# A change to a kernel

A Trainium2 kernel in Tile for eight cores. Each change is traced through the code before it is run; then its result is given, and at the end why.

## The inputs

From the reference program:

~~~python
D_MODEL = 1024
BATCH = 1
SEQ = 256
DEPTH = 2
N_MIXERS = 2
M_EXPAND = 2
M_D_INNER = M_EXPAND * D_MODEL
M_HEAD_DIM = 64
M_HEADS = M_D_INNER // M_HEAD_DIM
M_GROUPS = 8
M_HPG = M_HEADS // M_GROUPS
M_STATE = 128
M_CONV = 4
M_CHUNK = 128
M_CONV_DIM = M_D_INNER + 2 * M_GROUPS * M_STATE
M_IN_DIM = M_D_INNER + M_CONV_DIM + M_HEADS
M_NORM_GROUP = M_D_INNER // M_GROUPS
A_HEADS = D_MODEL // 128
A_HEAD_DIM = D_MODEL // A_HEADS // 2
A_V_DIM = 2 * A_HEAD_DIM
A_QK_DIM = A_HEADS * 2 * A_HEAD_DIM
A_QBLOCK = 128
FFN_DIM = ((8 * D_MODEL // 3 + 255) // 256) * 256
N_EXPERTS = 8
TOP_K = 2
EXPERT_DIM = 7 * D_MODEL // 2
MOE_BLOCK = 256
EPS = 1e-6
kernel_name = "hybrid_ssd_diffattn_moe_adaln"
~~~

## The kernel

This version passes the check below.

~~~python
import math
import concourse.bass as bass
from concourse import mybir
ALL = ("core_a", "core_b", "hbm")
BF = mybir.dt.bfloat16
F32 = mybir.dt.float32
I32 = mybir.dt.int32
ACT = mybir.ActivationFunctionType
ALU = mybir.AluOpType
AX = mybir.AxisListType
GROUPS = [list(range(8))]
EPS = 1e-6
LAMBDA_INIT = 0.8 - 0.6 * math.exp(-0.3)
NEG = -1e30
LNEXP = "natural_log_exp_and_others"
def input_shard_spec():
    return {
        "c": (None, ALL),
        "ada_w0": (ALL, None),
        "ada_w1": (ALL, None),
        "m_dt_bias": (ALL,),
        "m_a_log": (ALL,),
        "m_d_skip": (ALL,),
        "m_norm_g": (ALL,),
        "m_w_out": (ALL, None),
        "ffn_w_gate": (None, ALL),
        "ffn_w_up": (None, ALL),
        "ffn_w_down": (ALL, None),
        "a_w_o": (ALL, None),
        "moe_w_gate": (None, None, ALL),
        "moe_w_up": (None, None, ALL),
        "moe_w_down": (None, ALL, None),
    }
def kernel(tc, ins, outs):
    nc = tc.nc
    V, S, T, GP = nc.vector, nc.scalar, nc.tensor, nc.gpsimd
    out = outs[0]
    ins = {n: v[tuple(slice(None) for _ in v.shape)] for n, v in ins.items()}
    x = ins["x"][0]
    pid = nc.sync.partition_id()
    D = nc.sync.dma_start
    ES = 22528
    cst = tc.alloc_tile_pool(name="cst", bufs=1)
    ac = tc.alloc_tile_pool(name="ac", bufs=1)
    wk = tc.alloc_tile_pool(name="wk", bufs=1)
    moe = tc.alloc_tile_pool(name="moe", bufs=1)
    big = tc.alloc_tile_pool(name="big", bufs=1)
    ps = tc.alloc_tile_pool(name="ps", bufs=8, space=bass.MemoryType.PSUM)
    pools = [cst, ac, wk, moe, big, ps]
    def bump(pool, start):
        pos = [start]
        def alloc(shape, dt, name):
            n = 4 if dt in (F32, I32) else 2
            for d in shape[1:]:
                n *= d
            t = pool.tile(shape, dt, name=name, offset=pos[0])
            pos[0] += (n + 31) // 32 * 32
            return t
        alloc.pos = pos
        return alloc
    walloc = bump(big, 3 * ES)
    e1 = bump(moe, 0)
    e2 = bump(moe, 4160)
    e3 = bump(moe, 0)
    def wt(shape, nm):
        return walloc(shape, BF, nm)
    def bank(dt=F32):
        return ps.tile([128, 512 if dt == F32 else 1024], dt, name="bank", tag="bank")
    def mm(o, l, r, st, sp):
        T.matmul(o, lhsT=l, rhs=r, start=st, stop=sp)
    ET = mybir.EngineType
    reg = tc.manual_schedule(engines={ET.Activation, ET.PE, ET.DVE, ET.Pool, ET.SP})
    reg.__enter__()
    cT = cst.tile([128, 1], BF, name="cT")
    D(out=cT[:], in_=ins["c"].rearrange("o p -> p o"))
    ada0a = wt([128, 2048], "ada0a")
    xt_off = e1.pos[0]
    xt = e1([128, 2, 1024], BF, "xt")
    for i in range(2):
        D(out=xt[:, i, :], in_=x[128 * i:128 * i + 128, :])
    D(out=ada0a[:], in_=ins["ada_w0"][:, 0:2048])
    BR = (0, 64)
    brow = cst.tile([112, 128], BF, name="brow")
    D(out=brow[0:48, :], in_=ins["ada_b0"].rearrange("(a b) -> a b", b=128))
    win = ins["m_w_in"].rearrange("(k p) f -> p k f", p=128)
    w_bc = wt([128, 8, 256], "w_bc")
    w_x = wt([128, 8, 256], "w_x")
    w_z = wt([128, 8, 256], "w_z")
    prow = cst.tile([32, 128], BF, name="prow")
    V.memset(prow[:], 0.0)
    cw, cb = ins["m_conv_w"], ins["m_conv_b"]
    w_dt = cst.tile([128, 8, 4], BF, name="w_dt")
    D(out=w_dt[:], in_=win[:, :, bass.ds(pid * 4 + 6144, 4)])
    D(out=w_bc[:, :, 0:128], in_=win[:, :, bass.ds(pid * 128 + 4096, 128)])
    for b in range(2):
        D(out=prow[8 + 4 * b:12 + 4 * b, :], in_=cw[:, bass.ds(pid * 128 + 2048 + 1024 * b, 128)])
    D(out=prow[18:20, :], in_=cb[2048:4096].rearrange("(b r) -> b r", b=2)[:, bass.ds(pid * 128, 128)])
    D(out=w_bc[:, :, 128:256], in_=win[:, :, bass.ds(pid * 128 + 5120, 128)])
    D(out=prow[0:8, :], in_=cw[:, bass.ds(pid * 256, 256)].rearrange("t (j c) -> t j c", j=2))
    D(out=prow[16:18, :], in_=cb[bass.ds(pid * 256, 256)].rearrange("(j c) -> j c", j=2))
    D(out=w_x[:], in_=win[:, :, bass.ds(pid * 256 + 2048, 256)])
    hp = cst.tile([8, 2], BF, name="hp")
    for j, n in enumerate(("m_dt_bias", "m_a_log")):
        for h in range(2):
            D(out=hp[4 * h:4 * h + 4, j:j + 1], in_=ins[n].unsqueeze(1))
    D(out=w_z[:], in_=win[:, :, bass.ds(pid * 256, 256)])
    ada0b = wt([128, 4096], "ada0b")
    for q in range(2):
        D(out=ada0b[:, 2048 * q:2048 * q + 2048], in_=ins["ada_w0"][:, 2048 * q + 2048:2048 * q + 4096])
    dsk = cst.tile([128, 2], BF, name="dsk")
    w_mo = wt([128, 2, 1024], "w_mo")
    D(out=w_mo[:], in_=ins["m_w_out"].rearrange("(k p) f -> p k f", p=128))
    ada1 = wt([128, 6144], "ada1")
    for q in range(3):
        D(out=ada1[:, 2048 * q:2048 * q + 2048], in_=ins["ada_w1"][:, 2048 * q:2048 * q + 2048])
    for q in range(2):
        D(out=dsk[64 * q:64 * q + 64, :],
          in_=ins["m_d_skip"].rearrange("(j q) -> q j", q=2)[q:q + 1, :].to_broadcast([64, 2]))
    prow2 = cst.tile([32, 128], BF, name="prow2")
    V.memset(prow2[:], 0.0)
    D(out=prow2[0:2, :], in_=ins["m_norm_g"].rearrange("(a b) -> a b", b=128))
    D(out=prow2[2:3, :], in_=ins["a_subln_g"].unsqueeze(0))
    D(out=prow2[4:12, :], in_=ins["final_g"].rearrange("(a b) -> a b", b=128))
    D(out=brow[64:112, :], in_=ins["ada_b1"].rearrange("(a b) -> a b", b=128))
    xo = cst.tile([128, 2, 128], BF, name="xo")
    D(out=xo[:], in_=x.rearrange("(i p) d -> p i d", p=128)[:, :, bass.ds(pid * 128, 128)])
    w_fg = wt([128, 8, 352], "w_fg")
    w_fu = wt([128, 8, 352], "w_fu")
    for w, n in ((w_fg, "ffn_w_gate"), (w_fu, "ffn_w_up")):
        for h in range(4):
            D(out=w[:, 2 * h:2 * h + 2], in_=ins[n].rearrange("(k p) f -> p k f", p=128)[:, 2 * h:2 * h + 2])
    w_fd = wt([128, 3, 1024], "w_fd")
    for t in range(2):
        D(out=w_fd[:, t, :], in_=ins["ffn_w_down"][128 * t:128 * t + 128, :])
    D(out=w_fd[0:96, 2, :], in_=ins["ffn_w_down"][256:352, :])
    walloc.pos[0] = 5 * ES + 14336
    wqkv = ins["a_w_qkv"].rearrange("(k p) f -> p k f", p=128)
    w_qkv = wt([128, 3, 8, 128], "w_qkv")
    w_o = wt([128, 1024], "w_o")
    D(out=w_o[:], in_=ins["a_w_o"])
    wro = cst.tile([128, 8], BF, name="wro")
    D(out=wro[:], in_=ins["moe_w_router"][bass.ds(pid * 128, 128), :])
    lamv = cst.tile([128, 4, 64], BF, name="lamv")
    for j, n in enumerate(["a_lam_q1", "a_lam_k1", "a_lam_q2", "a_lam_k2"]):
        D(out=lamv[:, j, :], in_=ins[n].unsqueeze(0).to_broadcast([128, 64]))
    wes, wds = [], []
    for e in range(8):
        o = (e % 6) * ES
        wes.append(big.tile([128, 8, 896], BF, name=f"we{e}", offset=o))
        wds.append(big.tile([128, 4, 1024], BF, name=f"wd{e}", offset=o + 14336))
    def load_expert(e):
        mg = ins["moe_w_gate"][e].rearrange("(k p) f -> p k f", p=128)
        mu = ins["moe_w_up"][e].rearrange("(k p) f -> p k f", p=128)
        md = ins["moe_w_down"][e]
        n = 1 if e < 5 else 2
        for k in range(0, 8, n):
            D(out=wes[e][:, k:k + n, 0:448], in_=mg[:, k:k + n, :])
            D(out=wes[e][:, k:k + n, 448:896], in_=mu[:, k:k + n, :])
        n = 512 * n
        for t in range(3):
            for c in range(0, 1024, n):
                D(out=wds[e][:, t, c:c + n], in_=md[128 * t:128 * t + 128, c:c + n])
        GP.memset(wds[e][64:128, 3, :], 0.0)
        D(out=wds[e][0:64, 3, :], in_=md[384:448, :])
    ev0 = e1([128, 8, 16], F32, "evm0")
    mods_cc = tc.collective(replica_groups=GROUPS, shared_outs=[ev0[:]], sems=1)
    cc0 = mods_cc.__enter__()
    iob = cst.tile([128, 512], BF, name="iob")
    GP.iota(iob[:], pattern=[[1, 512]], base=-255, channel_multiplier=0, allow_small_or_imprecise_dtypes=True)
    ident = cst.tile([128, 128], BF, name="ident")
    V.memset(ident[:], 0.0)
    GP.affine_select(out=ident[:], in_=ident[:], compare_op=ALU.not_equal, fill=1.0, base=0,
                     pattern=[[-1, 128]], channel_multiplier=1)
    identf = cst.tile([128, 128], F32, name="identf")
    V.tensor_copy(identf[:], ident[:])
    ones = cst.tile([128, 128], BF, name="ones")
    V.memset(ones[:], 1.0)
    onesf = cst.tile([128, 128], F32, name="onesf")
    V.memset(onesf[:], 1.0)
    mneg = cst.tile([128, 128], BF, name="mneg")
    V.memset(mneg[:], 0.0)
    GP.affine_select(out=mneg[:], in_=mneg[:], compare_op=ALU.is_ge, fill=NEG, base=0,
                     pattern=[[1, 128]], channel_multiplier=-1)
    mcau = cst.tile([128, 128], BF, name="mcau")
    V.memset(mcau[:], 0.0)
    GP.affine_select(out=mcau[:], in_=mcau[:], compare_op=ALU.is_ge, fill=NEG, base=0,
                     pattern=[[-1, 128]], channel_multiplier=1)
    epst = cst.tile([128, 1], F32, name="epst")
    V.memset(epst[:], EPS)
    onet = cst.tile([128, 1], F32, name="onet")
    V.memset(onet[:], 1.0)
    sgn = cst.tile([8, 1], F32, name="sgn")
    V.memset(sgn[:], 1.0)
    V.memset(sgn[0:4, :], -1.0)
    A3 = e1([96, 256], BF, "A3")
    V.memset(A3[:], 0.0)
    on8s = e1([8, 256], F32, "on8s")
    V.memset(on8s[:], 1.0)
    selc = cst.tile([96, 8], BF, name="selc")
    GP.tensor_tensor(selc[:], ident[0:96, 0:8], ident[0:96, 32:40], ALU.add)
    GP.tensor_tensor(selc[:], selc[:], ident[0:96, 64:72], ALU.add)
    sel3 = e1([96, 4, 128], BF, "sel3")
    GP.tensor_copy(sel3[:], selc[:, 0:4].unsqueeze(2).to_broadcast([96, 4, 128]))
    nsel3 = e1([96, 4, 256], BF, "nsel3")
    GP.tensor_copy(nsel3[:], selc[:, 4:8].unsqueeze(2).to_broadcast([96, 4, 256]))
    selb = e1([32, 4, 256], BF, "selb")
    V.tensor_scalar(selb[:], ident[0:32, 16:20].unsqueeze(2).to_broadcast([32, 4, 256]), 0.5, None, op0=ALU.mult)
    ltri = cst.tile([128, 128], BF, name="ltri")
    GP.affine_select(out=ltri[:], in_=ones[:], compare_op=ALU.is_gt, fill=0.0, base=0,
                     pattern=[[1, 128]], channel_multiplier=-1)
    def fill(n):
        b = bank()
        for _ in range(n):
            mm(b[:], iob[:, 0:128], iob[:], True, True)
    fill(6)
    vid = nc.vector.partition_id()
    cs = cst.tile([128, 1], F32, name="cs")
    S.activation(cs[:], cT[:], ACT.Silu)
    nc.scalar.preload_act_table_set(LNEXP)
    chl = cst.tile([128, 2], BF, name="chl")
    V.tensor_copy(chl[:, 0:1], cs[:])
    V.tensor_tensor(chl[:, 1:2], cs[:], chl[:, 0:1], ALU.subtract)
    mods = cst.tile([128, 96], F32, name="mods")
    def adaln(wsrc, ncol, part):
        pm = bank()
        for j in range(ncol):
            mm(pm[:, 2 * j:2 * j + 2], wsrc(j), chl[:], True, True)
        V.tensor_reduce(out=part, in_=pm[:, 0:2 * ncol].rearrange("p (j t) -> p j t", t=2), axis=AX.X, op=ALU.add)
    def gather_mods(part, n, nm):
        ev = e1([128, 8, n], F32, nm)
        with tc.collective(replica_groups=GROUPS, shared_outs=[ev[:]], sems=1) as cc:
            (s,) = cc.sems
            inc = cc.remote_dma_broadcast_einops(ev[:], part, remote_sem=s, repeat="R p f -> S p R f")
            cc.wait_inc(s, inc, acquire=[ev[:]])
        return ev
    def sum_mods(ev, bias, dst):
        V.tensor_reduce(out=dst, in_=ev[:].rearrange("p r j -> p j r"), axis=AX.X, op=ALU.add)
        V.tensor_tensor(dst, dst, bias, ALU.add)
    ssx = cst.tile([128, 2, 2], F32, name="ssx")
    xr_off = e1.pos[0]
    xr = e1([128, 2, 1024], BF, "xr")
    h1 = e1([128, 8, 256], BF, "h1")
    for i in range(2):
        S.activation(xr[:, i, 0:512], xt[:, i, 0:512], ACT.Square, scale=1.0 / 32, accum_out=ssx[:, i, 0:1])
        V.scalar_tensor_tensor(xr[:, i, 512:1024], xt[:, i, 512:1024], 1.0 / 1024, xt[:, i, 512:1024],
                               op0=ALU.mult, op1=ALU.mult, accum_out=ssx[:, i, 1:2])
    def rstd(o, ms):
        S.activation(o, ms, ACT.Ln, bias=epst[0:o.shape[0], :])
        S.activation(o, o, ACT.Exp, scale=-0.5)
    rx = cst.tile([128, 2], F32, name="rx")
    V.tensor_tensor(rx[:], ssx[:, :, 0], ssx[:, :, 1], ALU.add)
    rstd(rx[:], rx[:])
    part0 = cst.tile([128, 16], F32, name="part0")
    adaln(lambda j: ada0a[:, 128 * j:128 * j + 128], 16, part0[:])
    inc0 = cc0.remote_dma_broadcast_einops(ev0[:], part0[:], remote_sem=cc0.sems[0], repeat="R p f -> S p R f")
    cc0.wait_inc(cc0.sems[0], inc0, acquire=[ev0[:]])
    mods_cc.__exit__(None, None, None)
    w_dt8 = cst.tile([128, 8, 8], BF, name="w_dt8")
    for h in range(2):
        GP.tensor_copy(w_dt8[:, :, 4 * h:4 * h + 4], w_dt[:])
    pb = bank(BF)
    bcol = cst.tile([128, 96], F32, name="bcol")
    def bias_cols(l):
        T.transpose(pb[:, 48 * l:48 * l + 48], brow[BR[l]:BR[l] + 48, :], ident[BR[l]:BR[l] + 48, BR[l]:BR[l] + 48])
        V.tensor_copy(bcol[:, 48 * l:48 * l + 48], pb[:, 48 * l:48 * l + 48])
        for m in (1, 4):
            sl = bcol[:, 48 * l + 8 * m:48 * l + 8 * m + 8]
            V.tensor_scalar(sl, sl, 1.0, None, op0=ALU.add)
    bias_cols(0)
    fill(2)
    pxs = [bank(BF) for _ in range(2)]
    for i in range(2):
        V.tensor_scalar(xr[:, i, :], xt[:, i, :], rx[:, i:i + 1], None, op0=ALU.mult)
        for k in range(8):
            T.transpose(pxs[k // 4][:, 256 * (k % 4) + 128 * i:256 * (k % 4) + 128 * i + 128],
                        xr[:, i, 128 * k:128 * k + 128], ident[:])
    fill(4)
    px = bank(BF)
    T.transpose(px[:, 0:32], prow[:], ident[0:32, 0:32])
    pcol = cst.tile([128, 32], F32, name="pcol")
    sum_mods(ev0, bcol[:, 0:16], mods[:, 0:16])
    V.tensor_copy(pcol[:], px[:, 0:32])
    for k in (0, 4, 1, 5, 2, 6, 3, 7):
        o = pxs[k // 4][:, 256 * (k % 4):256 * (k % 4) + 256]
        if k < 4:
            V.tensor_scalar(h1[:, k, :], o, mods[:, 8 + k:9 + k], mods[:, k:k + 1], op0=ALU.mult, op1=ALU.add)
        else:
            S.activation(h1[:, k, :], o, ACT.Identity, bias=mods[:, k:k + 1], scale=mods[:, 8 + k:9 + k])
    hpf = cst.tile([8, 2], F32, name="hpf")
    V.tensor_copy(hpf[:], hp[:])
    aneg = cst.tile([8, 1], F32, name="aneg")
    S.activation(aneg[:], hpf[:, 1:2], ACT.Exp)
    V.tensor_tensor(aneg[:], aneg[:], sgn[:], ALU.mult)
    pdt = bank()
    for n, k in enumerate((0, 4, 1, 5, 2, 6, 3, 7)):
        mm(pdt[0:8, 0:256], w_dt8[:, k, :], h1[:, k, :], n == 0, n == 7)
    pcs = e1([128, 4, 256], BF, "pcs")
    lhs = {0: lambda k: w_x[:, k, 0:128], 1: lambda k: w_x[:, k, 128:256],
           2: lambda k: w_bc[:, k, 0:128], 3: lambda k: w_bc[:, k, 128:256]}
    au = e1([8, 256], F32, "au")
    u = e1([8, 256], F32, "u")
    V.tensor_scalar(u[:], pdt[0:8, 0:256], hpf[:, 0:1], None, op0=ALU.add)
    V.scalar_tensor_tensor(au[:], u[:], -1.0, u[:], op0=ALU.mult, op1=ALU.min)
    dgc = e1([128, 4, 4, 128], BF, "dgc")
    for j in (2, 3, 0, 1):
        for t in range(4):
            c = 2 * t + j if j < 2 else 4 * j + t
            (GP if t < 2 else V).tensor_scalar(dgc[:, j, t, :], ident[:], pcol[:, c:c + 1], 0.5, op0=ALU.mult, op1=ALU.mult)
    S.activation(au[:], au[:], ACT.Exp)
    S.activation(au[:], au[:], ACT.Ln, bias=onet[0:8, :])
    dt8 = e1([8, 256], F32, "dt8")
    V.scalar_tensor_tensor(dt8[:], u[:], 0.0, au[:], op0=ALU.max, op1=ALU.add)
    dta = e1([8, 256], F32, "dta")
    V.tensor_scalar(dta[:], dt8[:], aneg[:], None, op0=ALU.mult)
    A8 = e1([8, 256], F32, "A8")
    V.tensor_tensor_scan(A8[:], on8s[:], dta[:], 0.0, op0=ALU.mult, op1=ALU.add)
    V.tensor_copy(A3[0:8, :], A8[:])
    r1 = e1([8, 256], F32, "r1")
    V.tensor_tensor(r1[:], A8[:], A3[0:8, :], ALU.subtract)
    mid = e1([8, 256], BF, "mid")
    V.tensor_copy(mid[:], r1[:])
    V.tensor_copy(A3[32:40, :], mid[:])
    V.tensor_tensor(A3[64:72, :], r1[:], mid[:], ALU.subtract)
    dskf = cst.tile([128, 2], F32, name="dskf")
    GP.tensor_copy(dskf[:], dsk[:])
    dgk = moe.tile([128, 2, 128], BF, name="dgk", offset=xt_off + 2048)
    for j in range(2):
        GP.tensor_scalar(dgk[:, j, :], ident[:], dskf[:, j:j + 1], None, op0=ALU.mult)
    w_mg = e1([128, 2, 1024], BF, "w_mg")
    cvo = e1([128, 4, 256], BF, "cvo")
    zs = e1([128, 2, 256], F32, "zs")
    def proj(j):
        pc = bank()
        for k in range(8):
            mm(pc[:, 0:256], lhs[j](k), h1[:, k, :], k == 0, k == 7)
        S.copy(pcs[:, j, :], pc[:, 0:256])
    def conv(j):
        pc = bank()
        for t in (3, 2, 1, 0):
            d = 3 - t
            mm(pc[:, d:256], dgc[:, j, t, :], pcs[:, j, 0:256 - d], t == 3, False)
        mm(pc[:, 0:256], prow[:], selb[:, j, :], False, True)
        th = moe.tile([128, 256], F32, name=f"th{j}", offset=xt_off + 1024 * (j % 2))
        S.activation(th[:], pc[:, 0:256], ACT.Tanh)
        V.scalar_tensor_tensor(cvo[:, j, :], th[:], 1.0, pc[:, 0:256], op0=ALU.add, op1=ALU.mult)
    def proj_z(j):
        pc = bank()
        for k in range(8):
            mm(pc[:, 0:256], w_z[:, k, 128 * j:128 * j + 128], h1[:, k, :], k == 0, k == 7)
        th = moe.tile([128, 256], F32, name=f"tz{j}", offset=xt_off + 1024 * j)
        S.activation(th[:], pc[:, 0:256], ACT.Tanh, scale=0.5)
        V.scalar_tensor_tensor(zs[:, j, :], th[:], 1.0, pc[:, 0:256], op0=ALU.add, op1=ALU.mult)
    proj(2)
    nc.scalar.preload_act_table_set("exp_and_others")
    proj(3)
    proj(0)
    conv(2)
    proj(1)
    conv(3)
    proj_z(0)
    conv(0)
    proj_z(1)
    conv(1)
    pT = bank()
    for i in range(2):
        T.transpose(pT[:, 8 * i:8 * i + 8], dt8[:, 128 * i:128 * i + 128], identf[0:8, 0:8])
    dtT = cst.tile([128, 2, 8], F32, name="dtT")
    V.tensor_copy(dtT[:], pT[:, 0:16].rearrange("p (i f) -> p i f", i=2))
    pS = bank()
    mm(pS[:, 0:256], cvo[:, 2, 0:128], cvo[:, 3, :], True, True)
    mm(pS[:, 256:384], cvo[:, 2, 128:256], cvo[:, 3, 128:256], True, True)
    M = moe.tile([128, 4, 384], BF, name="M", offset=xr_off + 1024)
    X = moe.tile([128, 2, 256], BF, name="X", offset=xr_off)
    dec = e1([128, 4, 384], F32, "dec")
    for h in range(4):
        pA = bank()
        mm(pA[:, 0:256], sel3[:, h, :], A3[:], True, False)
        mm(pA[:, 0:256], A3[:, 0:128], nsel3[:, h, :], False, False)
        mm(pA[:, 0:128], ident[:], mneg[:], False, True)
        mm(pA[:, 256:384], sel3[:, h, :], A3[:, 128:256], True, False)
        mm(pA[:, 256:384], A3[:, 128:256], nsel3[:, h, 0:128], False, False)
        mm(pA[:, 256:384], ident[:], mneg[:], False, True)
        S.activation(dec[:, h, :], pA[:, 0:384], ACT.Exp)
        V.tensor_tensor(M[:, h, :], dec[:, h, :], pS[:, 0:384], ALU.mult)
        if h == 1:
            pX = bank(BF)
            for i in range(2):
                for j in range(2):
                    T.transpose(pX[:, 256 * i + 128 * j:256 * i + 128 * j + 128], cvo[:, j, 128 * i:128 * i + 128], ident[:])
            for i in range(2):
                V.tensor_tensor(X[:, i, :].rearrange("p (h c) -> p h c", h=4),
                                pX[:, 256 * i:256 * i + 256].rearrange("p (h c) -> p h c", h=4),
                                dtT[:, i, 0:4].unsqueeze(2).to_broadcast([128, 4, 64]), ALU.mult)
    px2 = bank(BF)
    T.transpose(px2[:, 0:32], prow2[:], ident[0:32, 0:32])
    pcol2 = cst.tile([128, 32], F32, name="pcol2")
    V.tensor_copy(pcol2[:], px2[:, 0:32])
    for j in range(2):
        GP.tensor_scalar(w_mg[:, j, :], w_mo[:, j, :], pcol2[:, j:j + 1], 0.5, op0=ALU.mult, op1=ALU.mult)
    part1 = cst.tile([128, 80], F32, name="part1")
    adaln(lambda j: ada0b[:, 128 * j:128 * j + 128], 32, part1[:, 0:32])
    adaln(lambda j: ada1[:, 128 * j:128 * j + 128], 48, part1[:, 32:80])
    yT = e1([128, 2, 256], BF, "yT")
    sq = moe.tile([128, 2, 256], BF, name="sq", offset=xt_off)
    pYs = []
    for j in range(2):
        pY = bank()
        for hh in range(2):
            h = 2 * j + hh
            o = pY[64 * hh:64 * hh + 64, :]
            mm(o[:, 0:256], X[:, 0, 64 * h:64 * h + 64], M[:, h, 0:256], True, False)
            mm(o[:, 128:256], X[:, 1, 64 * h:64 * h + 64], M[:, h, 256:384], False, False)
        mm(pY[:, 0:256], dgk[:, j, :], cvo[:, j, :], False, True)
        pYs.append(pY)
        V.tensor_tensor(yT[:, j, :], pY[:, 0:256], zs[:, j, :], ALU.mult)
    nc.scalar.preload_act_table_set(LNEXP)
    for j in range(2):
        S.activation(sq[:, j, :], yT[:, j, :], ACT.Square, scale=0.5 / 16)
    ev1 = gather_mods(part1[:], 80, "evm1")
    pq = bank()
    for j in range(2):
        mm(pq[:, 0:256], ones[:], sq[:, j, :], j == 0, j == 1)
    Ry = e1([128, 256], F32, "Ry")
    load_expert(0)
    for j in range(3):
        for k in range(0, 8, 2):
            D(out=w_qkv[:, j, k:k + 2], in_=wqkv[:, k:k + 2, bass.ds(pid * 128 + 1024 * j, 128)])
    load_expert(1)
    rstd(Ry[:], pq[:, 0:256])
    P = ac.tile([128, 8, 256], BF, name="P", tag="P")
    for k2 in range(4):
        pp = bank()
        for kk in range(2):
            k = 2 * k2 + kk
            for j in range(2):
                mm(pp[:, 256 * kk:256 * kk + 256], w_mg[:, j, 128 * k:128 * k + 128], yT[:, j, :], j == 0, j == 1)
        V.tensor_tensor(P[:, 2 * k2:2 * k2 + 2, :], pp[:].rearrange("p (k t) -> p k t", k=2),
                        Ry[:].unsqueeze(1).to_broadcast([128, 2, 256]), ALU.mult)
    bias_cols(1)
    xd = cst.tile([128, 256], F32, name="xd")
    pxo = bank(BF)
    for i in range(2):
        T.transpose(pxo[:, 128 * i:128 * i + 128], xo[:, i, :], ident[:])
    V.tensor_copy(xd[:], pxo[:, 0:256])
    own = cst.tile([128, 13], F32, name="own")
    sum_mods(ev1, bcol[:, 16:96], mods[:, 16:96])
    V.tensor_copy(own[:, 0:12], mods[:].rearrange("p (m k) -> p k m", k=8)[:, bass.ds(vid, 1), :].rearrange("p o m -> p (o m)"))
    V.tensor_copy(own[:, 12:13], pcol2[:, 4:12][:, bass.ds(vid, 1)])
    kr = [128, 128, 96]
    def reduce_to(P, m, msg, nf=7):
        rv = wk.tile([128, 8, 256], BF, name="rv")
        with tc.collective(replica_groups=GROUPS, shared_outs=[rv[:]], sems=1) as cc:
            (s,) = cc.sems
            inc = cc.remote_dma_broadcast_einops(rv[:], P[:], remote_sem=s, rearrange="R p S f -> S p R f")
            cc.wait_inc(s, inc, acquire=[rv[:]])
        fill(nf)
        pr = bank()
        for R in range(8):
            mm(pr[:, 0:256], ident[:], rv[:, R, :], R == 0, R == 7)
        V.scalar_tensor_tensor(xd[:], pr[:, 0:256], own[:, m - 2:m - 1], xd[:], op0=ALU.mult, op1=ALU.add)
        s2 = wk.tile([128, 256], BF, name="s2")
        S.activation(s2[:], xd[:], ACT.Square, scale=1.0 / 32)
        V.tensor_scalar(msg, xd[:], own[:, m:m + 1], None, op0=ALU.mult)
        return s2
    def gather_x(m, nm, nf):
        msgf = wk.tile([128, 131], F32, name="msgx")
        V.tensor_copy(msgf[:].bitcast(BF)[:, 256:258], own[:, m - 1:m].to_broadcast([128, 2]))
        s2 = reduce_to(P, m, msgf[:].bitcast(BF)[:, 0:256])
        p2 = bank()
        for i in range(2):
            mm(p2[:, i:i + 1], s2[:, 128 * i:128 * i + 128], ones[:, 0:1], True, True)
        V.tensor_copy(msgf[:, 129:131], p2[:, 0:2])
        evf = e2([128, 8, 131], F32, nm)
        with tc.collective(replica_groups=GROUPS, shared_outs=[evf[:]], sems=1) as cc:
            (s,) = cc.sems
            inc = cc.remote_dma_broadcast_einops(evf[:], msgf[:], remote_sem=s, repeat="R p f -> S p R f")
            cc.wait_inc(s, inc, acquire=[evf[:]])
        fill(nf)
        return evf
    def rstd_rows(evf, nm):
        sm = e2([128, 2], F32, nm + "m")
        V.tensor_reduce(out=sm[:], in_=evf[:, :, 129:131].rearrange("p r i -> p i r"), axis=AX.X, op=ALU.add)
        rstd(sm[:], sm[:])
        dr = e2([128, 2, 128], F32, nm + "d")
        prs = bank()
        for i in range(2):
            V.tensor_scalar(dr[:, i, :], identf[:], sm[:, i:i + 1], None, op0=ALU.mult)
        def finish():
            for i in range(2):
                mm(prs[:, 128 * i:128 * i + 128], onesf[:], dr[:, i, :], True, True)
            Rt = e2([128, 256], F32, nm)
            S.copy(Rt[:], prs[:, 0:256])
            return Rt
        return finish
    evf = gather_x(4, "evA", 7)
    ev = evf[:].bitcast(BF)
    rows_A = rstd_rows(evf, "RtA")
    w_og = e2([128, 1024], BF, "w_og")
    GP.tensor_scalar(w_og[:], w_o[:], pcol2[:, 2:3], 1.0 - LAMBDA_INIT, op0=ALU.mult, op1=ALU.mult)
    mkc = cst.tile([128, 2, 9], BF, name="mkc")
    GP.memset(mkc[:], 0.0)
    act = e2([128, 3, 256], BF, "act")
    Rt = None
    for j, mw in enumerate(kr):
        pg = [bank(), bank()]
        for g, w in enumerate((w_fg, w_fu)):
            for k in range(8):
                mm(pg[g][0:mw, 0:257], w[:, k, 128 * j:128 * j + mw], ev[:, k, 0:257], k == 0, k == 7)
        if Rt is None:
            Rt = rows_A()
            nc.scalar.preload_act_table_set("silu_and_others")
        gu = e2([128, 2, 256], F32, f"fgu{j}")
        bf_ = cst.tile([128, 2], F32, name=f"bf{j}")
        for g in range(2):
            S.copy(bf_[0:mw, g:g + 1], pg[g][0:mw, 256:257])
        V.tensor_tensor(gu[0:mw, 0, :], pg[0][0:mw, 0:256], Rt[0:mw, :], ALU.mult)
        S.activation(gu[0:mw, 0, :], gu[0:mw, 0, :], ACT.Silu, bias=bf_[0:mw, 0:1])
        V.tensor_tensor(gu[0:mw, 1, :], pg[1][0:mw, 0:256], Rt[0:mw, :], ALU.mult)
        V.scalar_tensor_tensor(act[0:mw, j, :], gu[0:mw, 1, :], bf_[0:mw, 1:2], gu[0:mw, 0, :], op0=ALU.add, op1=ALU.mult)
    nc.scalar.preload_act_table_set(LNEXP)
    def project(lhs, rhs, K):
        P = ac.tile([128, 8, 256], BF, name="P", tag="P")
        pps = [bank() for _ in range(4)]
        for j in range(K):
            for k in range(8):
                mm(pps[k // 2][:, 256 * (k % 2):256 * (k % 2) + 256], lhs(j, k), rhs(j), j == 0 and k % 2 == 0, j == K - 1 and k % 2 == 1)
        for k2 in range(4):
            pp = pps[k2]
            o = P[:, 2 * k2:2 * k2 + 2, :]
            if k2 % 2:
                V.tensor_copy(o, pp[:].rearrange("p (k t) -> p k t", k=2))
            else:
                S.copy(o, pp[:].rearrange("p (k t) -> p k t", k=2))
        return P
    P = project(lambda j, k: w_fd[0:kr[j], j, 128 * k:128 * k + 128], lambda j: act[0:kr[j], j, :], 3)
    lam = cst.tile([128, 4], F32, name="lam")
    lp = e2([128, 2, 64], F32, "lp")
    for j in range(2):
        V.tensor_tensor(lp[:, j, :], lamv[:, 2 * j, :], lamv[:, 2 * j + 1, :], ALU.mult)
    V.tensor_reduce(out=lam[:, 0:2], in_=lp[:], axis=AX.X, op=ALU.add)
    S.activation(lam[:, 0:2], lam[:, 0:2], ACT.Exp)
    V.scalar_tensor_tensor(lam[:, 2:3], lam[:, 0:1], LAMBDA_INIT, lam[:, 1:2], op0=ALU.add, op1=ALU.subtract)
    V.tensor_scalar(lam[:, 3:4], lam[:, 2:3], -1.0, None, op0=ALU.mult)
    wrp = cst.tile([128, 8], F32, name="wrp")
    V.tensor_scalar(wrp[:], wro[:], own[:, 10:11], None, op0=ALU.mult)
    evf = gather_x(7, "evB", 8)
    ev = evf[:].bitcast(BF)
    rows_B = rstd_rows(evf, "RtB")
    for e in range(2, 6):
        load_expert(e)
    sg = moe.tile([128, 4, 256], BF, name="sg", offset=37696)
    ug = moe.tile([128, 4, 256], BF, name="ug", offset=37696 + 2048)
    GP.memset(sg[:], 0.0)
    GP.memset(ug[:], 0.0)
    pk = [bank() for _ in range(3)]
    for j in (1, 0, 2):
        for k in range(8):
            mm(pk[j][:, 0:257], w_qkv[:, j, k, :], ev[:, k, 0:257], k == 0, k == 7)
        if j == 1:
            Rt = rows_B()
    bqb = e2([128, 128], BF, "bqb")
    S.copy(bqb[:], pk[0][:, 256:257].to_broadcast([128, 128]))
    bv = cst.tile([128, 1], F32, name="bv")
    S.copy(bv[:], pk[2][:, 256:257])
    qk = e2([128, 2, 256], BF, "qk")
    V.scalar_tensor_tensor(qk[:, 1, :], pk[1][:, 0:256], 0.125, Rt[:], op0=ALU.mult, op1=ALU.mult)
    V.tensor_tensor(qk[:, 0, :], pk[0][:, 0:256], Rt[:], ALU.mult)
    psc = [[bank(), bank()], [bank(), bank()]]
    pes = [e2([128, 2, 128 * (i + 1)], BF, f"pe{i}") for i in range(2)]
    mxs = cst.tile([128, 2, 2], F32, name="mxs")
    sms = cst.tile([128, 2, 2], F32, name="sms")
    for i in (1, 0):
        W = 128 * (i + 1)
        for j in range(2):
            h = slice(64 * j, 64 * j + 64)
            o = psc[i][j][:, 0:W]
            mm(o, qk[h, 0, 128 * i:128 * i + 128], qk[h, 1, 0:W], True, False)
            mm(o, bqb[h, :], qk[h, 1, 0:W], False, False)
            mm(o[:, W - 128:W], ident[:], mcau[:], False, True)
    fill(2)
    vf = e2([128, 256], F32, "vf")
    vT = e2([128, 256], BF, "vT")
    for i in (1, 0):
        W = 128 * (i + 1)
        for j in range(2):
            V.tensor_reduce(out=mxs[:, i, j:j + 1], in_=psc[i][j][:, 0:W], axis=AX.X, op=ALU.max, negate=True)
            S.activation(pes[i][:, j, :], psc[i][j][:, 0:W], ACT.Exp, bias=mxs[:, i, j:j + 1], accum_out=sms[:, i, j:j + 1])
        if i == 1:
            V.tensor_tensor(vf[:], pk[2][:, 0:256], Rt[:], ALU.mult)
            V.tensor_scalar(vT[:], vf[:], bv[:], None, op0=ALU.add)
    pvt = bank(BF)
    for i in range(2):
        T.transpose(pvt[:, 128 * i:128 * i + 128], vT[:, 128 * i:128 * i + 128], ident[:])
    vt = e2([128, 2, 128], BF, "vt")
    V.tensor_copy(vt[:].rearrange("p i e -> p (i e)"), pvt[:, 0:256])
    rc = cst.tile([128, 2], F32, name="rc")
    epss = cst.tile([128, 2], F32, name="epss")
    ms = cst.tile([128, 2], F32, name="ms")
    oT = e2([128, 256], BF, "oT")
    pas, peTs = [None, None], [None, None]
    for i in (1, 0):
        pas[i] = bank(BF)
        for j in range(2):
            for b in range(i + 1):
                n = (i + 1) * j + b
                T.transpose(pas[i][:, 128 * n:128 * n + 128], pes[i][:, j, 128 * b:128 * b + 128], ident[:])
        peTs[i] = e2([128, 2, i + 1, 128], BF, f"peT{i}")
        dst = peTs[i][:].rearrange("p j b q -> p (j b q)")
        if i == 1:
            V.tensor_copy(dst, pas[i][:, 0:512])
        else:
            S.copy(dst, pas[i][:, 0:256])
    V.reciprocal(rc[:], sms[:, :, 1])
    V.tensor_tensor(rc[:], rc[:], sms[:, :, 0], ALU.mult)
    V.tensor_scalar(rc[:], rc[:], lam[:, 3:4], None, op0=ALU.mult)
    V.scalar_tensor_tensor(epss[:], sms[:, :, 0], EPS, sms[:, :, 0], op0=ALU.mult, op1=ALU.mult)
    pos = [None, None]
    for i in (1, 0):
        pos[i] = bank()
        for j in range(2):
            for b in range(i + 1):
                mm(pos[i][:, 128 * j:128 * j + 128], peTs[i][:, j, b, :], vt[:, b, :], b == 0, b == i)
    fill(3)
    poT = bank(BF)
    o1s = e2([128, 2, 128], F32, "o1s")
    od = e2([128, 2, 128], F32, "od")
    sqo = e2([128, 128], BF, "sqo")
    on = e2([128, 2, 128], BF, "on")
    for i in (1, 0):
        V.tensor_scalar(o1s[:, i, :], pos[i][:, 128:256], rc[:, i:i + 1], None, op0=ALU.mult)
        V.tensor_tensor(od[:, i, :], pos[i][:, 0:128], o1s[:, i, :], ALU.add)
        S.activation(sqo[:], od[:, i, :], ACT.Square, scale=128.0 ** -0.5, accum_out=ms[:, i:i + 1])
        S.activation(ms[:, i:i + 1], ms[:, i:i + 1], ACT.Ln, bias=epss[:, i:i + 1])
        S.activation(ms[:, i:i + 1], ms[:, i:i + 1], ACT.Exp, scale=-0.5)
    for i in (1, 0):
        V.tensor_scalar(on[:, i, :], od[:, i, :], ms[:, i:i + 1], None, op0=ALU.mult)
        T.transpose(poT[:, 128 * i:128 * i + 128], on[:, i, :], ident[:])
    V.tensor_copy(oT[:], poT[:, 0:256])
    P = project(lambda j, k: w_og[:, 128 * k:128 * k + 128], lambda j: oT[:], 1)
    msgf = e2([128, 154], F32, "msg")
    msg = msgf[:].bitcast(BF)
    wrof = cst.tile([128, 8], F32, name="wrof")
    V.tensor_copy(wrof[:], wro[:])
    pls = bank()
    mm(pls[:, 0:8], own[:, 9:10].to_broadcast([128, 128]), wrof[:], True, True)
    V.tensor_copy(msgf[:, 146:154], pls[:, 0:8])
    ab = wk.tile([128, 256], BF, name="ab")
    s2 = reduce_to(P, 10, ab[:])
    pm4 = bank()
    for i in range(2):
        mm(pm4[:, 9 * i:9 * i + 8], xd[:, 128 * i:128 * i + 128], wrp[:], True, True)
    pta = bank(BF)
    for i in range(2):
        T.transpose(pta[:, 128 * i:128 * i + 128], ab[:, 128 * i:128 * i + 128], ident[:])
    for i in range(2):
        mm(pm4[:, 9 * i + 8:9 * i + 9], s2[:, 128 * i:128 * i + 128], ones[:, 0:1], True, True)
    S.copy(msg[:, 0:256], pta[:, 0:256])
    V.tensor_copy(msgf[:, 128:146], pm4[:, 0:18])
    Rvf = e3([128, 8, 154], F32, "Rv")
    Rv = Rvf[:].bitcast(BF)
    with tc.collective(replica_groups=GROUPS, shared_outs=[Rvf[:]], sems=1) as cc:
        (s,) = cc.sems
        inc = cc.remote_dma_broadcast_einops(Rvf[:], msgf[:], remote_sem=s, repeat="R p f -> S p R f")
        cc.wait_inc(s, inc, acquire=[Rvf[:]])
    xtok = cst.tile([128, 256], F32, name="xtok")
    pxt = bank()
    for i in range(2):
        T.transpose(pxt[:, 128 * i:128 * i + 128], xd[:, 128 * i:128 * i + 128], identf[:])
    V.tensor_copy(xtok[:], pxt[:, 0:256])
    rows = cst.tile([128, 2, 128], F32, name="rows")
    dgf = cst.tile([128, 2, 128], F32, name="dgf")
    prw = bank()
    for n in range(2):
        V.tensor_scalar(dgf[:, n, :], identf[:], own[:, 11 + n:12 + n], None, op0=ALU.mult)
        mm(prw[:, 128 * n:128 * n + 128], onesf[:], dgf[:, n, :], True, True)
    V.tensor_copy(rows[:].rearrange("p n f -> p (n f)"), prw[:, 0:256])
    fill(7)
    sums_ = cst.tile([128, 26], F32, name="sums")
    V.tensor_reduce(out=sums_[:], in_=Rvf[:, :, 128:154].rearrange("p r f -> p f r"), axis=AX.X, op=ALU.add)
    sums = sums_[:, 0:18].rearrange("p (i f) -> p i f", i=2)
    lsh = sums_[:, 18:26]
    rt = cst.tile([128, 2], F32, name="rt")
    rstd(rt[:], sums[:, :, 8])
    hs_off = e3.pos[0]
    hS = e3([128, 2, 8, 128], BF, "hS")
    S.activation(hS[:, 0], Rv[:, :, 0:128], ACT.Copy, scale=rt[:, 0:1])
    S.activation(hS[:, 1, 0:3], Rv[:, 0:3, 128:256], ACT.Copy, scale=rt[:, 1:2])
    GP.tensor_scalar(hS[:, 1, 3:8], Rv[:, 3:8, 128:256], rt[:, 1:2], None, op0=ALU.mult)
    lg = cst.tile([128, 2, 8], F32, name="lg")
    mx8 = cst.tile([128, 2, 8], F32, name="mx8")
    for i in range(2):
        V.scalar_tensor_tensor(lg[:, i, :], sums[:, i, 0:8], rt[:, i:i + 1], lsh, op0=ALU.mult, op1=ALU.add)
    for i in range(2):
        V.max(mx8[:, i, :], lg[:, i, :])
    mk = cst.tile([128, 2, 8], BF, name="mk")
    V.tensor_tensor(mk[:], lg[:], mx8[:, :, 1:2].to_broadcast([128, 2, 8]), ALU.is_ge)
    for i in range(2):
        V.tensor_tensor_scan(mkc[:, i, 1:9], onesf[:, 0:8], mk[:, i, :], 0.0, op0=ALU.mult, op1=ALU.add)
    mkb = cst.tile([128, 2, 8], F32, name="mkb")
    V.tensor_scalar(mkb[:], mk[:], 1024.0, -1279.0, op0=ALU.mult, op1=ALU.add)
    pk4 = bank()
    o = pk4[:, 0:16].rearrange("p (i e) -> p i e", i=2)
    mm(o, ltri[:], mk[:], True, False)
    mm(pk4[:, 8:16], ones[:], mk[:, 0, :], False, False)
    for i in range(2):
        mm(o, ones[:], mkc[:, i, 0:8].unsqueeze(1).to_broadcast([128, 2, 8]), False, i == 1)
    for i in range(2):
        mm(pk4[:, 16:24], ones[:], mk[:, i, :], i == 0, i == 1)
    for i in range(2):
        mm(pk4[:, 24:32], ones[:], mkc[:, i, 0:8], i == 0, i == 1)
    sl = cst.tile([128, 2, 8], F32, name="sl")
    V.tensor_tensor(sl[:], o, mkb[:], ALU.add)
    sx = cst.tile([128, 2, 8], F32, name="sx")
    for i in range(2):
        V.max(sx[:, i, :], sl[:, i, :])
    regs = cst.tile([1, 17], I32, name="regs")
    V.tensor_scalar(regs[:, 0:8], pk4[0:1, 16:24], 1.0, 256.0, op0=ALU.max, op1=ALU.min)
    V.tensor_scalar(regs[:, 8:16], pk4[0:1, 24:32], 512.0, None, op0=ALU.min)
    o7 = cst.tile([1, 1], F32, name="o7")
    V.tensor_scalar(o7[:], pk4[0:1, 31:32], 512.0, 256.0, op0=ALU.min, op1=ALU.max)
    V.tensor_scalar(regs[:, 16:17], o7[:], 256.0, None, op0=ALU.subtract)
    Pm = e3([128, 2, 512], BF, "Pm")
    pm2 = e3([128, 2, 512], BF, "pm2")
    def one_hots(hf):
        c = slice(256 * hf, 256 * hf + 256)
        for i in range(2):
            V.tensor_scalar(Pm[:, i, c], iob[:, c], sx[:, i, 0:1], None, op0=ALU.is_equal)
            V.tensor_scalar(pm2[:, i, c], iob[:, c], sx[:, i, 1:2], None, op0=ALU.is_equal)
            V.tensor_tensor(Pm[:, i, c], Pm[:, i, c], pm2[:, i, c], ALU.add)
    one_hots(0)
    one_hots(1)
    le = cst.tile([128, 2, 8], F32, name="le")
    GP.tensor_tensor(le[:], lg[:], mx8[:, :, 0:1].to_broadcast([128, 2, 8]), ALU.subtract)
    S.activation(le[:], le[:], ACT.Exp)
    nc.scalar.preload_act_table_set("silu_and_others")
    GP.tensor_tensor(le[:], le[:], mk[:], ALU.mult)
    why = "clamped to the range on chip"
    nreg = {}
    def load_counts(et):
        _, r = nc.values_load_multi_w_load_instructions(
            regs[0:1, 0:8], engines=[et], min_val=1, max_val=256, skip_runtime_bounds_check_because=why)
        eng = {ET.PE: T, ET.Activation: S, ET.DVE: V}[et]
        for e0 in (0, 4):
            eng.move_shape([eng.shape_register(8 + e0 + e) for e in range(4)], [[(1, r[e0 + e])] for e in range(4)])
            if eng is not T:
                eng.move_shape([eng.shape_register(e0 + e) for e in range(4)], [[(1, r[e0 + e]), (256, 2)] for e in range(4)])
    load_counts(ET.PE)
    load_counts(ET.Activation)
    xg_off = e3.pos[0]
    Xg = e3([128, 8, 768], BF, "Xg")
    GP.memset(Xg[:, :, 512:768], 0.0)
    YT = e3([128, 8, 768], BF, "YT")
    Ye = moe.tile([128, 8, 256], BF, name="Ye", offset=0)
    GP.memset(Ye[:], 0.0)
    def gather(hf):
        c = slice(256 * hf, 256 * hf + 256)
        for k2 in range(4):
            pg = bank()
            for kk in range(2):
                k = 2 * k2 + kk
                for i in range(2):
                    mm(pg[:, 256 * kk:256 * kk + 256], hS[:, i, k, :], Pm[:, i, c], i == 0, i == 1)
            if k2 % 2 == 0:
                V.tensor_tensor(Xg[:, 2 * k2:2 * k2 + 2, c], pg[:].rearrange("p (k t) -> p k t", k=2),
                                mods[:, 72 + 2 * k2:74 + 2 * k2].unsqueeze(2).to_broadcast([128, 2, 256]), ALU.add)
            else:
                for k in (2 * k2, 2 * k2 + 1):
                    S.activation(Xg[:, k, c], pg[:, 256 * (k % 2):256 * (k % 2) + 256], ACT.Identity, bias=mods[:, 72 + k:73 + k])
    gather(0)
    gather(1)
    load_counts(ET.DVE)
    _, sreg = nc.values_load_multi_w_load_instructions(
        regs[0:1, 8:16], engines=[ET.DVE], min_val=0, max_val=512, skip_runtime_bounds_check_because=why)
    _, (xreg,) = nc.values_load_multi_w_load_instructions(
        regs[0:1, 16:17], engines=[ET.DVE], min_val=0, max_val=256, skip_runtime_bounds_check_because=why)
    e3.pos[0] += 4096
    aes, Xes = [], []
    for b in range(2):
        aes.append(e3([128, 4, 256], BF, f"ae{b}"))
        Xes.append(e3([128, 8, 256], BF, f"Xe{b}"))
    def take(e):
        V.tensor_copy(Xes[e % 2][:], Xg[:, :, bass.ds(sreg[e], 256)])
    def gate_up(e):
        we = wes[e]
        rT = T.shape_register(8 + e)
        Xe = Xg[:, :, 0:256] if e == 0 else Xes[e % 2][:]
        bk = [bank() for _ in range(4)]
        tiles = (3, 4, 5, 6, 0, 1, 2)
        order = [(k, m) for k in range(8) for m in range(7)] if e > 6 else [(k, m) for m in range(7) for k in range(8)]
        for k, m in order:
            o = bk[m // 2][:, 256 * (m % 2):256 * (m % 2) + 256].shape_from_register(rT)
            c = 128 * tiles[m]
            T.matmul(o, lhsT=we[:, k, c:c + 128], rhs=Xe[:, k, :].shape_from_register(rT),
                     start=k == 0 and (e < 7 or m % 2 == 0), stop=k == 7 and (e < 7 or m % 2 == 1 or m == 6))
        return [b[:].rearrange("p (m n) -> p m n", m=2) for b in bk]
    def hidden(e, b3):
        s2, s1 = S.shape_register(e), S.shape_register(8 + e)
        v2, v1 = V.shape_register(e), V.shape_register(8 + e)
        V.tensor_copy(ug[0:64, 0:2, :].shape_from_register(v2), b3[0][64:128, 0:2, :].shape_from_register(v2))
        V.tensor_copy(ug[64:128, 0, :].shape_from_register(v1), b3[0][0:64, 1, :].shape_from_register(v1))
        V.tensor_copy(ug[64:128, 1:3, :].shape_from_register(v2), b3[1][0:64, 0:2, :].shape_from_register(v2))
        V.tensor_copy(ug[0:64, 2:4, :].shape_from_register(v2), b3[1][64:128, 0:2, :].shape_from_register(v2))
        S.activation(sg[:, 0:2, :].shape_from_register(s2), b3[2].shape_from_register(s2), ACT.Silu)
        S.activation(sg[:, 2, :].shape_from_register(s1), b3[3][:, 0, :].shape_from_register(s1), ACT.Silu)
        S.activation(sg[0:64, 3, :].shape_from_register(s1), b3[0][0:64, 0, :].shape_from_register(s1), ACT.Silu)
        GP.tensor_tensor(aes[e % 2][:, 0:2], sg[:, 0:2], ug[:, 0:2], ALU.mult)
        V.tensor_tensor(aes[e % 2][:, 2:4], sg[:, 2:4], ug[:, 2:4], ALU.mult)
    def down(e):
        wd, ae = wds[e], aes[e % 2]
        rT = T.shape_register(8 + e)
        bs = [bank() for _ in range(4)]
        def acc(k, t, st, sp):
            o = bs[k // 2][:, 256 * (k % 2):256 * (k % 2) + 256].shape_from_register(rT)
            T.matmul(o, lhsT=wd[:, t, 128 * k:128 * k + 128], rhs=ae[:, t, :].shape_from_register(rT), start=st, stop=sp)
        if e == 7:
            for t in range(4):
                for k in range(8):
                    acc(k, t, t == 0 and k % 2 == 0, t == 3 and k % 2 == 1)
        for k2 in range(4):
            if e < 7:
                for k in (2 * k2, 2 * k2 + 1):
                    for t in range(4):
                        acc(k, t, t == 0, t == 3)
            eng = S if k2 % 2 == 0 else V
            r2 = eng.shape_register(e)
            dst = Ye[:, 2 * k2:2 * k2 + 2, :].shape_from_register(r2)
            src = bs[k2][:].rearrange("p (k n) -> p k n", k=2).shape_from_register(r2)
            if eng is S:
                S.activation(dst, src, ACT.Copy)
            else:
                V.tensor_copy(dst, src)
        if e < 7:
            V.tensor_copy(YT[:, :, bass.ds(sreg[e], 256)], Ye[:])
        else:
            for k in (0, 4):
                V.tensor_copy(YTb[:, k:k + 4, :][:, :, bass.ds(xreg, 256)], Ye[:, k:k + 4, :])
    gs = cst.tile([128, 2], F32, name="gs")
    sgt = cst.tile([128, 2, 2], F32, name="sgt")
    eqm = cst.tile([128, 8], F32, name="eqm")
    def gate_piece(n):
        if n == 1:
            V.tensor_reduce(out=gs[:], in_=le[:], axis=AX.X, op=ALU.add)
            V.reciprocal(gs[:], gs[:])
            V.tensor_tensor(le[:], le[:], gs[:].unsqueeze(2).to_broadcast([128, 2, 8]), ALU.mult)
        elif n in (2, 3):
            i = n - 2
            for t in range(2):
                V.scalar_tensor_tensor(eqm[:], sl[:, i, :], sx[:, i, t:t + 1], le[:, i, :], op0=ALU.is_equal, op1=ALU.mult,
                                       accum_out=sgt[:, t, i:i + 1])
        elif n in (4, 5):
            i = n - 4
            V.tensor_scalar(Pm[:, i, :], iob[:], sx[:, i, 0:1], sgt[:, 0, i:i + 1], op0=ALU.is_equal, op1=ALU.mult)
            V.tensor_scalar(pm2[:, i, :], iob[:], sx[:, i, 1:2], sgt[:, 1, i:i + 1], op0=ALU.is_equal, op1=ALU.mult)
        elif n == 6:
            for i in range(2):
                V.tensor_tensor(Pm[:, i, :], Pm[:, i, :], pm2[:, i, :], ALU.add)
    PwT = moe.tile([128, 4, 256], BF, name="PwT", offset=hs_off)
    def transpose_gates():
        pt = bank(BF)
        for c in range(4):
            for i in range(2):
                T.transpose(pt[:, 256 * c + 128 * i:256 * c + 128 * i + 128], Pm[:, i, 128 * c:128 * c + 128], ident[:])
        S.copy(PwT[:].rearrange("p c t -> p (c t)"), pt[:])
    rv2a = big.tile([128, 8, 256], BF, name="rv2a", offset=3 * ES)
    rv2b = big.tile([128, 8, 256], BF, name="rv2b", offset=3 * ES + 4096)
    YTb = big.tile([128, 8, 512], BF, name="YTb", offset=4 * ES)
    def step(e):
        b3 = gate_up(e)
        if e < 7:
            take(e + 1)
        hidden(e, b3)
    for e in range(7):
        step(e)
        if e:
            down(e - 1)
            if e < 3:
                load_expert(e + 5)
        gate_piece(e)
    step(7)
    transpose_gates()
    down(6)
    y_cc = tc.collective(replica_groups=GROUPS, shared_outs=[rv2a[:], rv2b[:]], sems=2)
    cc = y_cc.__enter__()
    sa, sb = cc.sems
    ia = cc.remote_dma_broadcast_einops(rv2a[:], YT[:, :, 0:256], remote_sem=sa, rearrange="R p S f -> S p R f")
    V.tensor_copy(YTb[:, :, 0:256], YT[:, :, 256:512])
    down(7)
    nc.scalar.preload_act_table_set(LNEXP)
    ib = cc.remote_dma_broadcast_einops(rv2b[:], YTb[:, :, 0:256], remote_sem=sb, rearrange="R p S f -> S p R f")
    cc.wait_inc(sa, ia, acquire=[rv2a[:]])
    cc.wait_inc(sb, ib, acquire=[rv2b[:]])
    y_cc.__exit__(None, None, None)
    YS = moe.tile([128, 4, 128], BF, name="YS", offset=xg_off + 8192)
    for hf, rv2 in enumerate((rv2a, rv2b)):
        if hf:
            fill(4)
        pys = bank()
        for c in range(2):
            for R in range(8):
                mm(pys[:, 128 * c:128 * c + 128], rv2[:, R, 128 * c:128 * c + 128], ident[:], R == 0, R == 7)
        V.tensor_tensor(YS[:, 2 * hf:2 * hf + 2], pys[:, 0:256].rearrange("p (c d) -> p c d", c=2),
                        rows[:, 0:1, :].to_broadcast([128, 2, 128]), ALU.mult)
    po2 = bank()
    for i in range(2):
        for c in range(4):
            mm(po2[:, 128 * i:128 * i + 128], PwT[:, c, 128 * i:128 * i + 128], YS[:, c, :], c == 0, c == 3)
    V.tensor_tensor(xtok[:], xtok[:], po2[:, 0:256], ALU.add)
    mof = wk.tile([128, 130], F32, name="mo")
    mo = mof[:].bitcast(BF)
    jk = wk.tile([128, 128], BF, name="jk")
    for i in range(2):
        S.activation(jk[:], xtok[:, 128 * i:128 * i + 128], ACT.Square, scale=1.0 / 32, accum_out=mof[:, 128 + i:129 + i])
    V.tensor_tensor(mo[:, 0:256].rearrange("p (i d) -> p i d", i=2), xtok[:].rearrange("p (i d) -> p i d", i=2),
                    rows[:, 1:2, :].to_broadcast([128, 2, 128]), ALU.mult)
    Ro2f = big.tile([128, 8, 130], F32, name="Ro2", offset=2 * ES)
    Ro2 = Ro2f[:].bitcast(BF)
    with tc.collective(replica_groups=GROUPS, shared_outs=[Ro2f[:]], sems=1) as cc:
        (s,) = cc.sems
        inc = cc.remote_dma_broadcast_einops(Ro2f[:], mof[:], remote_sem=s, repeat="R p f -> S p R f")
        cc.wait_inc(s, inc, acquire=[Ro2f[:]])
    fs = cst.tile([128, 2], F32, name="fs")
    V.tensor_reduce(out=fs[:], in_=Ro2f[:, :, 128:130].rearrange("p r i -> p i r"), axis=AX.X, op=ALU.add)
    fr = cst.tile([128, 2], F32, name="fr")
    rstd(fr[:], fs[:])
    o16 = big.tile([128, 2, 8, 128], BF, name="o16", offset=2 * ES + 8192)
    S.activation(o16[:, 1, 5:8], Ro2[:, 5:8, 128:256], ACT.Copy, scale=fr[:, 1:2])
    V.tensor_scalar(o16[:, 0], Ro2[:, :, 0:128], fr[:, 0:1], None, op0=ALU.mult)
    V.tensor_scalar(o16[:, 1, 0:5], Ro2[:, 0:5, 128:256], fr[:, 1:2], None, op0=ALU.mult)
    for i in range(2):
        nc.sync.dma_start(out=out[0, 128 * i:128 * i + 128, :], in_=o16[:, i].rearrange("p r d -> p (r d)"))
    reg.__exit__(None, None, None)
    for p in reversed(pools):
        p.release()
~~~

## The check

Each version is built for the chip and then run in the instruction-level simulator with its race detector on. The run must end, and the outputs must be finite and agree with the reference within bounds. A version can fail by a data race, a semaphore race, a deadlock, NaN or inf, wrong values, a read of memory that it has not written, or a refusal by the build. The simulator fills memory that was never written with NaN and refuses most reads of bytes that still belong to an earlier tile. Tile gives a tile its slot at its first write; tiles of one tag take their slots in the order in which the code first writes them, while other ready work may be reordered; a deadlock over slots is found when the kernel is built.

## Change 1, to the kernel above

~~~diff
--- before.py
+++ after.py
@@ -662,6 +662,12 @@
         (s,) = cc.sems
         inc = cc.remote_dma_broadcast_einops(Rvf[:], msgf[:], remote_sem=s, repeat="R p f -> S p R f")
         cc.wait_inc(s, inc, acquire=[Rvf[:]])
+    xg_off = e3.pos[0]
+    Xg = e3([128, 8, 768], BF, "Xg")
+    GP.memset(Xg[:, :, 512:768], 0.0)
+    YT = e3([128, 8, 768], BF, "YT")
+    Ye = wk.tile([128, 8, 256], BF, name="rv")
+    GP.memset(Ye[:], 0.0)
     xtok = cst.tile([128, 256], F32, name="xtok")
     pxt = bank()
     for i in range(2):
@@ -708,17 +714,13 @@
         mm(pk4[:, 16:24], ones[:], mk[:, i, :], i == 0, i == 1)
     for i in range(2):
         mm(pk4[:, 24:32], ones[:], mkc[:, i, 0:8], i == 0, i == 1)
+    fill(4)
     sl = cst.tile([128, 2, 8], F32, name="sl")
     V.tensor_tensor(sl[:], o, mkb[:], ALU.add)
     sx = cst.tile([128, 2, 8], F32, name="sx")
     for i in range(2):
         V.max(sx[:, i, :], sl[:, i, :])
     regs = cst.tile([1, 17], I32, name="regs")
-    V.tensor_scalar(regs[:, 0:8], pk4[0:1, 16:24], 1.0, 256.0, op0=ALU.max, op1=ALU.min)
-    V.tensor_scalar(regs[:, 8:16], pk4[0:1, 24:32], 512.0, None, op0=ALU.min)
-    o7 = cst.tile([1, 1], F32, name="o7")
-    V.tensor_scalar(o7[:], pk4[0:1, 31:32], 512.0, 256.0, op0=ALU.min, op1=ALU.max)
-    V.tensor_scalar(regs[:, 16:17], o7[:], 256.0, None, op0=ALU.subtract)
     Pm = e3([128, 2, 512], BF, "Pm")
     pm2 = e3([128, 2, 512], BF, "pm2")
     def one_hots(hf):
@@ -728,6 +730,11 @@
             V.tensor_scalar(pm2[:, i, c], iob[:, c], sx[:, i, 1:2], None, op0=ALU.is_equal)
             V.tensor_tensor(Pm[:, i, c], Pm[:, i, c], pm2[:, i, c], ALU.add)
     one_hots(0)
+    V.tensor_scalar(regs[:, 0:8], pk4[0:1, 16:24], 1.0, 256.0, op0=ALU.max, op1=ALU.min)
+    V.tensor_scalar(regs[:, 8:16], pk4[0:1, 24:32], 512.0, None, op0=ALU.min)
+    o7 = cst.tile([1, 1], F32, name="o7")
+    V.tensor_scalar(o7[:], pk4[0:1, 31:32], 512.0, 256.0, op0=ALU.min, op1=ALU.max)
+    V.tensor_scalar(regs[:, 16:17], o7[:], 256.0, None, op0=ALU.subtract)
     one_hots(1)
     le = cst.tile([128, 2, 8], F32, name="le")
     GP.tensor_tensor(le[:], lg[:], mx8[:, :, 0:1].to_broadcast([128, 2, 8]), ALU.subtract)
@@ -744,14 +751,6 @@
             eng.move_shape([eng.shape_register(8 + e0 + e) for e in range(4)], [[(1, r[e0 + e])] for e in range(4)])
             if eng is not T:
                 eng.move_shape([eng.shape_register(e0 + e) for e in range(4)], [[(1, r[e0 + e]), (256, 2)] for e in range(4)])
-    load_counts(ET.PE)
-    load_counts(ET.Activation)
-    xg_off = e3.pos[0]
-    Xg = e3([128, 8, 768], BF, "Xg")
-    GP.memset(Xg[:, :, 512:768], 0.0)
-    YT = e3([128, 8, 768], BF, "YT")
-    Ye = moe.tile([128, 8, 256], BF, name="Ye", offset=0)
-    GP.memset(Ye[:], 0.0)
     def gather(hf):
         c = slice(256 * hf, 256 * hf + 256)
         for k2 in range(4):
@@ -767,6 +766,8 @@
                 for k in (2 * k2, 2 * k2 + 1):
                     S.activation(Xg[:, k, c], pg[:, 256 * (k % 2):256 * (k % 2) + 256], ACT.Identity, bias=mods[:, 72 + k:73 + k])
     gather(0)
+    load_counts(ET.PE)
+    load_counts(ET.Activation)
     gather(1)
     load_counts(ET.DVE)
     _, sreg = nc.values_load_multi_w_load_instructions(
@@ -798,8 +799,8 @@
         v2, v1 = V.shape_register(e), V.shape_register(8 + e)
         V.tensor_copy(ug[0:64, 0:2, :].shape_from_register(v2), b3[0][64:128, 0:2, :].shape_from_register(v2))
         V.tensor_copy(ug[64:128, 0, :].shape_from_register(v1), b3[0][0:64, 1, :].shape_from_register(v1))
-        V.tensor_copy(ug[64:128, 1:3, :].shape_from_register(v2), b3[1][0:64, 0:2, :].shape_from_register(v2))
-        V.tensor_copy(ug[0:64, 2:4, :].shape_from_register(v2), b3[1][64:128, 0:2, :].shape_from_register(v2))
+        S.activation(ug[64:128, 1:3, :].shape_from_register(s2), b3[1][0:64, 0:2, :].shape_from_register(s2), ACT.Copy)
+        S.activation(ug[0:64, 2:4, :].shape_from_register(s2), b3[1][64:128, 0:2, :].shape_from_register(s2), ACT.Copy)
         S.activation(sg[:, 0:2, :].shape_from_register(s2), b3[2].shape_from_register(s2), ACT.Silu)
         S.activation(sg[:, 2, :].shape_from_register(s1), b3[3][:, 0, :].shape_from_register(s1), ACT.Silu)
         S.activation(sg[0:64, 3, :].shape_from_register(s1), b3[0][0:64, 0, :].shape_from_register(s1), ACT.Silu)
@@ -891,9 +892,10 @@
     cc.wait_inc(sb, ib, acquire=[rv2b[:]])
     y_cc.__exit__(None, None, None)
     YS = moe.tile([128, 4, 128], BF, name="YS", offset=xg_off + 8192)
+    fill(4)
     for hf, rv2 in enumerate((rv2a, rv2b)):
         if hf:
-            fill(4)
+            fill(2)
         pys = bank()
         for c in range(2):
             for R in range(8):
~~~

### Trace

1. Hunks in order.
 - After the `Rvf` collective: `Xg`, `YT` and the `Xg` memset move up. `Ye` leaves moe offset 0 for `wk.tile(..., name="rv")`, and its memset moves up.
 - After the `pk4` matmuls: `fill(4)`, one new bank.
 - The `regs`/`o7` writes move behind `one_hots(0)`.
 - The PE and Activation `load_counts` move behind `gather(0)`.
 - `hidden`: two `ug` copies from `b3[1]` go from VectorE to ScalarE.
 - Tail: `fill(4)` before the loop, `fill(2)` inside it.

2. Bytes of `e3`. `Rv` is 8·154·4 = 4928, so it takes 0..4928. `Xg` takes 8·768·2 = 12288: 4928..17216. `YT` takes 17216..29504, `hS` 29504..33600, `Pm` 33600..35648, `pm2` 35648..37696. The passing order also reached 37696 with the same tiles, so `e3.pos[0] += 4096` still skips exactly `sg`/`ug` (37696..41792), and the `ae`/`Xe` tiles end at 54080 as before. `Xg` does not touch `Rv`, which is still to be read by `hS` and `sums_`.

3. Does any new place cover bytes still in use? `e2` from 4160: `evA` to 8352, `RtAm`/`RtAd` to 9408, `w_og` to 11456, `act` to 12992, `RtA` to 14016, three `fgu` to 20160, `lp` to 20672, `evB` to 24864, row tiles to 26944, then the attention tiles to 36672, and `msg` 36672..37312. `Xg` lies over `evA`, `w_og`, `act` and `fgu`, whose last readers stand before the memset. `pm2` now lies over `msg`, which the broadcast sends. Its first write in `one_hots(0)` therefore has to wait for that send; Tile makes a tile's release depend on all its accessors, the sending DMA included. The program reuses `P` and `msgx` in single slots after broadcasts in that way. No cycle: the send depends on nothing later.

4. Derived offsets. `hs_off` is 29504, so `PwT` takes 29504..31552 inside `hS`, last read in `gather(1)`. `YS` at 4928+8192 = 13120..14144 lies inside `Xg`, last read by the expert steps. Both new owners write after those reads.

5. `Ye` under name "rv". If the name is the tag, it takes the single 4096-byte slot whose last use is `mm(pr..., rv[:, R, :])` in `reduce_to(P, 10, ...)`. All eight incoming blocks were acquired before those matmuls, and no later `reduce_to` asks for the slot. The first write is `GP.memset(Ye[:], 0.0)` over the full shape, before any `take`-sized copy reads unwritten columns. `rv` itself is a name of three earlier calls, so sharing needs no extra space; the repeated name is the only evidence for the tag.

6. `pk4` and `fill(4)`. Does the filler clobber counts not yet read? It takes another bank, and `o` is a view held outside `fill`. `pk4` stays owned until the late `regs` reads. Later allocations are filler, four for `gather(0)`, four for `gather(1)`: the eighth is the last of `gather(1)`, and VectorE reads `regs` sources before evacuating any gather bank. No slot cycle.

7. Registers. `regs[:, 0:8]` is written on VectorE before `one_hots(1)`, and the PE and ScalarE loads now come after `gather(0)`, whose matmuls and activations use fixed shapes. First users are `gate_up(0)` and `hidden(0)`, both later. DVE loads are unmoved.

8. ScalarE copies. `s2` is assigned at the top of `hidden`, with shape (1,r),(256,2), matching two 256-wide slabs. Source is fp32 PSUM, destination bf16 SBUF, which the Trainium skill's PSUM page allows ScalarE to read. Partitions go 0→64 and 64→0; the Trainium skill does not forbid different start partitions for ScalarE. `ACT.Copy` is filler in every table set by the ScalarE page, and `down` already runs it.

9. Who orders `ug` now? Trip e=0: VectorE writes [0:64,0:2] and [64:128,0]; ScalarE writes [64:128,1:3] and [0:64,2:4]; the regions are disjoint and together cover 0..3 apart from [64:128,3], zeroed by memset. GpSimd reads slabs 0:2 and VectorE 2:4, each after both writers by tracked dependencies. Trip 3 and trip 7: ScalarE's writes wait for the previous two multiplies, which precede in program order. Bank 1 is read by ScalarE alone; bank 0 sharing is tracked. No circular wait.

10. Tail fillers write their own banks from `iob`, before `pys`; the first runs while PE would wait.

11. The riskiest new access is `pm2` over the sent `msg`, closed by the release rule; next is the cross-partition ScalarE copy. Nothing fails on the printed lines, so a pass is forecast.

Verdict before the run: it passes the check (chance of passing: 82 in 100).

### Result

The version passed the check.

## Why change 1 passed

A near version deadlocked:

~~~text
concourse.bass_interp.DeadlockException: Deadlock detected!
Tile we6_202 (needed by I-1759, InstDMACopy from kernel.py::157) is waiting for a slot of tag 'offset=0 bytes=14336 bufs=1 align_bytes=32' of pool 'big' (bufs=1); all of that tag's slots are held by we0_190.
Tile Ye_1314 (needed by I-1315, InstMemset from kernel.py::670) is waiting for a slot of tag 'offset=0 bytes=4096 bufs=1 align_bytes=32' of pool 'moe' (bufs=1); live tiles on the bytes of that tag's free slots: Rv_1306.
If the tiles on a line above must be live at the same time, raise bufs= for their tag or give some of them another tag.
[cut]
~~~

From that version to this one (the hunks that bear on the fault; 4 others are left out):

~~~diff
--- before.py
+++ after.py
@@ -667,5 +667,5 @@
     GP.memset(Xg[:, :, 512:768], 0.0)
     YT = e3([128, 8, 768], BF, "YT")
-    Ye = moe.tile([128, 8, 256], BF, name="Ye", offset=0)
+    Ye = wk.tile([128, 8, 256], BF, name="rv")
     GP.memset(Ye[:], 0.0)
     xtok = cst.tile([128, 256], F32, name="xtok")
~~~

The delicate spot is the early `GP.memset(Ye[:], 0.0)`, now just behind the `Rvf` collective and the `Xg` memset. `Rv` takes 8·154·4 = 4928 bytes at moe offset 0 and is still to be read: by the `sums_` reduction, by two `S.activation` calls into `hS`, and by `GP.tensor_scalar(hS[:, 1, 3:8], Rv[:, 3:8, 128:256], ...)`, which stands behind the memset on the Pool engine.

The line that keeps it right is `Ye = wk.tile([128, 8, 256], BF, name="rv")`. It takes `Ye` off the bytes of `Rv`. If the name is the tag, it uses the 4096-byte slot whose last readers, the `mm(pr[:, 0:256], ident[:], rv[:, R, :], ...)` of `reduce_to(P, 10, ab[:])`, come earlier.

The near version kept `offset=0`. The message has `Ye_1314`, needed by I-1315 InstMemset, waiting on bytes where `Rv_1306` is live. A Pool reader of `Rv` stands after that memset, so with Pool named in `manual_schedule` the wait likely closes on itself. The `we6_202` line is likely a consequence: experts that would free `we0_190` come later.

The unchanged kernel also used offset 0, protected because its memset followed the `hS` reads. The deciding rule, from the message, is that a tile gets no slot while another live tile holds its bytes.

On a chip. No chip run of this version is shown, and a pass in the simulator leaves that open.

The trace in hindsight. The forecast was right. Step 5 holds what decided it: `Ye` sits in `wk`, and if the name is the tag, the `rv` slot's last readers precede the memset. Step 2 recorded `Rv` at 0..4928, but no step said that `Ye` at offset 0 would meet it, and step 11 ranked `pm2` over `msg` higher.

Step 6 is false in "the eighth is the last of `gather(1)`": one filler bank, four for `gather(0)` and four for `gather(1)` make nine, so the eighth is the third of `gather(1)`. The conclusion stands, since the `pk4` reads precede both gathers' evacuations on VectorE.

Step 9 is false in "each after both writers" for VectorE: in `ug` slabs 2:4 only ScalarE writes per trip.

Step 3 closed `pm2` over the sent `msg` by the release rule, and the pass agrees with it. Steps 5 and 8 left the name as tag and the partition-shifting copies open; the simulator pass settles the copies for the check only.

To carry over. When a tile's first write moves earlier, list the live tiles on its bytes and check whether any remaining reader of them stands behind that write on the same engine.
